# A change to a kernel

A Trainium2 kernel in Tile for eight cores. Each change is traced through the code before it is run; then its result is given, and at the end why.

## The inputs

From the reference program:

~~~python
D_MODEL = 1024
BATCH = 1
SEQ = 512
DEPTH = 1
DIFF_HEADS = 4
DIFF_HD = 64
DIFF_VD = 2 * DIFF_HD
DIFF_W = DIFF_HEADS * DIFF_VD
NSA_HEADS = 8
NSA_KV = 2
NSA_GQ = NSA_HEADS // NSA_KV
NSA_HD = 64
NSA_W = NSA_HEADS * NSA_HD
MIX_W = DIFF_W + NSA_W
CMP_LEN = 32
CMP_STRIDE = 16
CMP_HIDDEN = 256
SLC_BLOCK = 64
SLC_TOPK = 16
WINDOW = 512
Q_BLOCK = 128
SLC_Q_CHUNK = 64
N_BUCKETS = 32
MAX_DISTANCE = 128
N_BIAS_HEADS = DIFF_HEADS + NSA_HEADS
D_FF = -(-8 * D_MODEL // (3 * 256)) * 256
NSA_KV_W = NSA_KV * NSA_HD
N_IN = 3 * DIFF_HEADS * 2 * DIFF_HD + NSA_W + 6 * NSA_KV_W + 3 * NSA_HEADS
NEG = -1e30
EPS = 1e-6
kernel_name = "hymba_diff_nsa_block"
_drawn_inputs = setup_float32
def setup_float32(seed: int = 0) -> dict:
    key = jax.random.key(0)
    ks = jax.random.split(key, 24)
    f32 = jnp.float32
    nrm = lambda k, shape, s: (jax.random.normal(k, shape, f32) * s)
    gain = lambda k, shape: 1.0 + 0.05 * jax.random.normal(k, shape, f32)
    L = DEPTH
    return {
        "x": jax.random.normal(ks[0], (BATCH, SEQ, D_MODEL), f32),
        "norm1": gain(ks[1], (L, D_MODEL)),
        "w_in": nrm(ks[2], (L, D_MODEL, N_IN), D_MODEL ** -0.5),
        "lambda_q1": nrm(ks[3], (L, DIFF_HD), 0.1),
        "lambda_k1": nrm(ks[4], (L, DIFF_HD), 0.1),
        "lambda_q2": nrm(ks[5], (L, DIFF_HD), 0.1),
        "lambda_k2": nrm(ks[6], (L, DIFF_HD), 0.1),
        "diff_subln": gain(ks[7], (L, DIFF_VD)),
        "cmp_pos_k": nrm(ks[8], (L, CMP_LEN, NSA_HD), 0.5),
        "cmp_w1_k": nrm(ks[9], (L, CMP_LEN * NSA_HD, CMP_HIDDEN), (CMP_LEN * NSA_HD) ** -0.5),
        "cmp_w2_k": nrm(ks[10], (L, CMP_HIDDEN, NSA_HD), CMP_HIDDEN ** -0.5),
        "cmp_pos_v": nrm(ks[11], (L, CMP_LEN, NSA_HD), 0.5),
        "cmp_w1_v": nrm(ks[12], (L, CMP_LEN * NSA_HD, CMP_HIDDEN), (CMP_LEN * NSA_HD) ** -0.5),
        "cmp_w2_v": nrm(ks[13], (L, CMP_HIDDEN, NSA_HD), CMP_HIDDEN ** -0.5),
        "nsa_norm": gain(ks[14], (L, NSA_W)),
        "w_out": nrm(ks[15], (L, MIX_W, D_MODEL), MIX_W ** -0.5),
        "norm2": gain(ks[16], (L, D_MODEL)),
        "w_gate": nrm(ks[17], (L, D_MODEL, D_FF), D_MODEL ** -0.5),
        "w_up": nrm(ks[18], (L, D_MODEL, D_FF), D_MODEL ** -0.5),
        "w_down": nrm(ks[19], (L, D_FF, D_MODEL), D_FF ** -0.5),
        "rel_bias": nrm(ks[20], (N_BUCKETS, N_BIAS_HEADS), 0.5),
        "final_norm": gain(ks[21], (D_MODEL,)),
    }
def setup_float32(seed=0):
    import zlib
    import numpy as np
    out = dict(_drawn_inputs(seed))
    spreads = {}
    factors = {'lambda_q1': 4.361, 'lambda_k1': 3.167, 'lambda_q2': 8.0}
    for name, (base, spread) in spreads.items():
        noise = np.random.default_rng([zlib.crc32(name.encode()), seed]).standard_normal(out[name].shape)
        drawn = base * np.exp(spread * noise) if base else spread * noise
        out[name] = __import__('jax').numpy.asarray(drawn.astype(out[name].dtype))
    for name, factor in factors.items():
        out[name] = (out[name] * factor).astype(out[name].dtype)
    return out
def setup_inputs():
    return {k: jnp.asarray(v).astype(jnp.bfloat16) for k, v in setup_float32(0).items()}
~~~

## The kernel

This version passes the check below.

~~~python
import math
from contextlib import ExitStack
import ml_dtypes
import numpy as np
import concourse.bass as bass
from concourse.masks import make_identity
from concourse import mybir
AF = mybir.ActivationFunctionType
ALU = mybir.AluOpType
AX = mybir.AxisListType
BF = mybir.dt.bfloat16
F32 = mybir.dt.float32
C8 = ("core_a", "core_b", "hbm")
RG = [list(range(8))]
NEG = -1e30
EPS = 1e-6
def input_shard_spec():
    return {
        "cmp_w1_k": (None, None, C8),
        "cmp_w1_v": (None, None, C8),
        "w_gate": (None, None, C8),
        "w_up": (None, None, C8),
        "w_down": (None, C8, None),
    }
def _bucket(d):
    if d < 16:
        return d
    return min(31, 16 + int(math.log(d / 16) / math.log(8) * 16))
def _tables():
    eye = np.eye(128, dtype=np.float32)
    anti = eye[::-1].copy()
    t = np.arange(512).reshape(4, 128).T
    n = np.arange(32)
    ok = (n[None, None, :] * 16 + 31 <= t[:, :, None]) & (n < 31)
    cmask = np.where(ok, 0.0, NEG).astype(np.float32)
    has = (t >= 31).astype(np.float32)
    hot = np.zeros((128, 384), np.float32)
    for m in range(383):
        d = 255 - m
        if d < 0:
            hot[32, m] = NEG
        else:
            hot[_bucket(d), m] += 1.0
            hot[31, m] -= 1.0
    sel = np.zeros((128, 2, 32), np.float32)
    for p in range(128):
        for b in range(2):
            sel[p, b, b * 16 + p % 16] = 1.0
    selx = np.zeros((128, 2, 2, 32), np.float32)
    for hf in range(2):
        for bp in range(2):
            for m in range(32):
                selx[hf * 64 + bp * 32 + m, bp, hf, m] = 1.0
    cst = np.concatenate([anti, sel.reshape(128, 64), selx.reshape(128, 128), cmask.reshape(128, 128), has], axis=1)
    per = np.zeros((8, 128, 68), np.float32)
    for c in range(8):
        g = c // 4
        for d in range(64):
            per[c, g * 64 + d, d] = 1.0
        per[c, g * 64:(g + 1) * 64, 64] = 0.125
        per[c, :, 65] = 1.0 - (c % 2)
        per[c, :, 66] = -float(c % 2)
    i = np.arange(128)
    pair = np.concatenate([
        (i[:, None] % 64 == i[None, :64]),
        (i[:, None] % 32 == i[None, :] % 32),
        (i[:, None] % 64 == i[None, :] % 64) & (i[:, None] < 64),
        (i[:, None] % 64 == i[None, :] % 64),
    ], axis=1).astype(np.float32)
    b = ml_dtypes.bfloat16
    return hot[:33].astype(b), cst.astype(b), per.astype(b), pair
def kernel(tc, ins, outs):
    nc = tc.nc
    out = outs[0]
    hot_np, cst_np, per_np, pair_np = _tables()
    hot_d = nc.inline_tensor(hot_np, name="c_hot")
    cst_d = nc.inline_tensor(cst_np, name="c_cst")
    per_d = nc.inline_tensor(per_np, name="c_per")
    pair_d = nc.inline_tensor(pair_np, name="c_pair")
    PE, DVE, ACT, POOL, SP = nc.tensor, nc.vector, nc.scalar, nc.gpsimd, nc.sync
    with ExitStack() as es:
        sb = es.enter_context(tc.sbuf_pool(name="sb", bufs=1))
        wk = es.enter_context(tc.sbuf_pool(name="wk", bufs=3))
        pmm = es.enter_context(tc.psum_pool(name="pmm", bufs=4))
        ptp = es.enter_context(tc.psum_pool(name="ptp", bufs=2))
        po = es.enter_context(tc.psum_pool(name="po", bufs=2))
        dp = es.enter_context(tc.tile_pool(name="dr", bufs=1, space=bass.MemoryType.DRAM))
        kvT = sb.tile([128, 6, 512], BF, name="kvT")
        gall = sb.tile([64, 8, 64], BF, name="gall")
        dall = sb.tile([64, 8, 128], BF, name="dall")
        nall = sb.tile([64, 8, 64], BF, name="nall")
        hall = [sb.tile([128, 8, 4, 64], BF, name=f"hall{i}") for i in range(2)]
        rball = sb.tile([128, 8, 64], F32, name="rball")
        dr = [sb.tile([128, 2, 1024], BF, name=f"drr{z}") for z in range(2)]
        yall = [sb.tile([128, 2, 1024], BF, name=f"yall{z}") for z in range(2)]
        shared = [kvT, gall, dall, nall, hall[0], hall[1], rball, dr[0], dr[1], yall[0], yall[1]]
        ces = ExitStack()
        cc = ces.enter_context(tc.collective(replica_groups=RG, shared_outs=[t[:] for t in shared], sems=len(shared)))
        sem_of = {id(t): cc.sems[i] for i, t in enumerate(shared)}
        total = {}
        def send(dst_tile, dst, src, done=True, **kw):
            key = id(dst_tile)
            inc = cc.remote_dma_broadcast_einops(dst, src, remote_sem=sem_of[key], **kw)
            total[key] = total.get(key, 0) + inc
            if done:
                cc.wait_inc(sem_of[key], total[key], acquire=[dst_tile[:]])
        es.enter_context(tc.manual_schedule())
        xt = sb.tile([128, 4, 1024], BF, name="xt")
        xv = ins["x"][0].rearrange("(b p) d -> p b d", p=128)
        grow = sb.tile([8, 128], BF, name="grow")
        hot = sb.tile([33, 384], BF, name="hot_t")
        tab = sb.tile([33, 2], BF, name="tab")
        DVE.memset(tab[:], 1.0)
        ident = sb.tile([128, 128], BF, name="ident")
        make_identity(nc, ident[:])
        identf = sb.tile([128, 128], F32, name="identf")
        make_identity(nc, identf[:])
        nhalf = sb.tile([128, 64], F32, name="nhalf")
        DVE.memset(nhalf[:], -0.5)
        def filler(n, src, cols):
            scr = ptp.tile([128, 512], F32, name="tp")
            for _ in range(n):
                PE.matmul(scr[:, 0:cols], lhsT=ident[:], rhs=src[:, 0:cols], start=True, stop=True)
        SP.dma_start(out=xt[:, 0], in_=xv[:, 0])
        SP.dma_start(out=grow[:], in_=ins["norm1"][0].rearrange("(j p) -> j p", p=128))
        SP.dma_start(out=xt[:, 1], in_=xv[:, 1])
        SP.dma_start(out=hot[:], in_=hot_d[:, :])
        SP.dma_start(out=xt[:, 2], in_=xv[:, 2])
        SP.dma_start(out=xt[:, 3], in_=xv[:, 3])
        pid = SP.partition_id()
        w3 = ins["w_in"][0].rearrange("(a p) d -> p a d", p=128)
        SP.dma_start(out=tab[0:32, 0:1], in_=ins["rel_bias"][:, bass.ds(pid + 4, 1)])
        SP.dma_start(out=tab[0:32, 1:2], in_=ins["rel_bias"][:, bass.ds(pid // 2, 1)])
        wA = sb.tile([128, 8, 6, 16], BF, name="wA")
        srcA = w3[:, :, 2048:2816].rearrange("p a (u s) -> p a u s", u=6)[:, :, :, bass.ds(pid * 16, 16)]
        for u in range(6):
            SP.dma_start(out=wA[:, :, u], in_=srcA[:, :, u])
        wB = sb.tile([128, 8, 128], BF, name="wB")
        SP.dma_start(out=wB[:, :, 0:64], in_=w3[:, :, bass.ds(pid * 64, 64)])
        SP.dma_start(out=wB[:, :, 64:128], in_=w3[:, :, bass.ds(pid * 64 + 512, 64)])
        fs = sb.tile([2, 384], BF, name="fs")
        fd = dp.tile([2, 384], BF, name="fd")
        wV = sb.tile([128, 8, 131], BF, name="wV")
        wC = sb.tile([128, 8, 64], BF, name="wC")
        per = sb.tile([128, 68], BF, name="per")
        cst = sb.tile([128, 452], BF, name="cst")
        anti = cst[:, 0:128]
        sel = cst[:, 128:192].rearrange("p (b m) -> p b m", b=2)
        selx = cst[:, 192:320].rearrange("p (b h m) -> p b h m", b=2, h=2)
        cmask = cst[:, 320:448].rearrange("p (b n) -> p b n", b=4)
        hascmp = cst[:, 448:452]
        selg = per[:, 0:64]
        def rsqrt(dst, ss, n, scale, cols):
            tmp = wk.tile([128, 8], F32, name="rs_tmp")
            DVE.tensor_scalar(tmp[0:n, 0:cols], ss, scale, EPS, op0=ALU.mult, op1=ALU.add)
            POOL.tensor_tensor(dst, tmp[0:n, 0:cols], nhalf[0:n, 0:cols], op=ALU.pow)
        hT = sb.tile([128, 8, 512], BF, name="hT")
        ss1 = sb.tile([128, 4], F32, name="ss1")
        rs1 = sb.tile([128, 4], F32, name="rs1")
        g1f = sb.tile([128, 8], F32, name="g1f")
        tps = [[pmm.tile([128, 4, 256], BF, name="mm") for _ in range(2)] for _ in range(2)]
        filler(10, ident, 128)
        for b in range(4):
            for j in range(8):
                PE.transpose(tps[b // 2][j // 4][:, j % 4, (b % 2) * 128:(b % 2) * 128 + 128],
                             xt[:, b, j * 128:(j + 1) * 128], ident[:])
            if b == 0:
                pgn = ptp.tile([128, 8], BF, name="tp")
                PE.transpose(pgn[:], grow[:], ident[0:8, 0:8])
                DVE.tensor_copy(g1f[:], pgn[:])
            if b == 1:
                filler(1, xt[:, 0], 512)
            junk = wk.tile([128, 1024], BF, name="junk")
            ACT.activation(junk[:], xt[:, b], AF.Square, accum_out=ss1[:, b:b + 1])
            if b % 2:
                for j in range(8):
                    DVE.tensor_scalar(hT[:, j, (b // 2) * 256:(b // 2) * 256 + 256], tps[b // 2][j // 4][:, j % 4],
                                      g1f[:, j:j + 1], None, op0=ALU.mult)
                    if j == 1:
                        rsqrt(rs1[:, b - 1:b + 1], ss1[:, b - 1:b + 1], 128, 1.0 / 1024, 2)
        pF = ptp.tile([2, 384], F32, name="tp")
        PE.matmul(pF[:], lhsT=tab[:], rhs=hot[:], start=True, stop=True)
        ACT.copy(fs[:], pF[:])
        SP.dma_start(out=fd[:], in_=fs[:])
        SP.dma_start(out=wV[:, :, 0:128], in_=w3[:, :, bass.ds((pid // 2) * 128 + 1024, 128)])
        SP.dma_start(out=wV[:, :, 128:131], in_=w3[:, :, bass.ds(pid * 3 + 2816, 3)])
        SP.dma_start(out=wC[:], in_=w3[:, :, bass.ds(pid * 64 + 1536, 64)])
        SP.dma_start(out=per[:], in_=per_d[bass.ds(pid, 1), :, :].rearrange("o p c -> (o p) c"))
        SP.dma_start(out=cst[:], in_=cst_d[:, :])
        T3 = sb.tile([128, 2, 256], BF, name="T3")
        fa = fd[:]
        for i in (1, 0):
            SP.dma_start(out=T3[:, i, :],
                         in_=bass.AP(tensor=fa.tensor, offset=fa.offset + i * 384, ap=[[1, 128], [1, 256]]))
        w1 = sb.tile([128, 2, 16, 32], BF, name="w1")
        wo = sb.tile([128, 8, 1024], BF, name="wo")
        wos = ins["w_out"][0].rearrange("(j p) d -> p j d", p=128)
        wg = sb.tile([128, 8, 352], BF, name="wg")
        wgs = ins["w_gate"][0].rearrange("(j p) d -> p j d", p=128)
        wu = sb.tile([128, 8, 352], BF, name="wu")
        wus = ins["w_up"][0].rearrange("(j p) d -> p j d", p=128)
        wd = sb.tile([128, 3, 1024], BF, name="wd")
        wds = ins["w_down"][0, 0:256].rearrange("(k p) d -> p k d", p=128)
        xo = sb.tile([128, 512], BF, name="xo")
        pairm = sb.tile([128, 448], F32, name="pairm")
        gf = sb.tile([128, 256], BF, name="gf")
        big = [(wo[:, 2 * z:2 * z + 2], wos[:, 2 * z:2 * z + 2]) for z in range(4)]
        for z in range(2):
            big.append((wg[:, 4 * z:4 * z + 4], wgs[:, 4 * z:4 * z + 4]))
            big.append((wu[:, 4 * z:4 * z + 4], wus[:, 4 * z:4 * z + 4]))
        big += [(wd[:, 0], wds[:, 0]), (wd[:, 1], wds[:, 1]), (wd[0:96, 2], ins["w_down"][0, 256:352])]
        def prefetch(n=1):
            for _ in range(n):
                dst, src = big.pop(0)
                ix = (slice(0, 1),) + (0,) * (len(dst.shape) - 2) + (slice(0, 1),)
                DVE.memset(dst[ix], 0.0)
                SP.dma_start(out=dst, in_=src)
        def early_big(n):
            for _ in range(n):
                dst, src = big.pop(0)
                SP.dma_start(out=dst, in_=src)
        def late_small():
            xs = ins["x"][0].rearrange("(b s p) (h c) -> s h b p c", b=4, p=16, h=2)
            for h in range(2):
                SP.dma_start(out=xo[64 * h:64 * h + 64], in_=xs[bass.ds(pid, 1), h])
            SP.dma_start(out=pairm[:], in_=pair_d[:, :])
            for q in range(4):
                SP.dma_start(
                    out=gf[32 * q:32 * q + 32],
                    in_=ins["final_norm"][q * 256:(q + 1) * 256].rearrange("(o c) -> o c", o=1).to_broadcast([32, 256]),
                )
        perf = sb.tile([128, 4], F32, name="perf")
        filler(2, xt[:, 1], 512)
        pRB = ptp.tile([128, 512], F32, name="tp")
        for b in range(4):
            PE.matmul(pRB[:, b * 128:(b + 1) * 128], lhsT=rs1[:, b:b + 1].to_broadcast([128, 128]),
                      rhs=identf[:], start=True, stop=True)
        RB = sb.tile([128, 512], F32, name="RB")
        ACT.copy(RB[:], pRB[:])
        pA = pmm.tile([128, 512], F32, name="mm")
        for j in range(8):
            PE.matmul(pA[0:96], lhsT=wA[:, j].rearrange("p u s -> p (u s)"), rhs=hT[:, j, :],
                      start=(j == 0), stop=(j == 7))
        kvm = sb.tile([96, 512], BF, name="kvm")
        DVE.tensor_mul(kvm[:], pA[0:96], RB[0:96])
        send(kvT, kvT[:], kvm[:], repeat="R (u p) c -> S (R p) u c", sizes={"p": 16})
        DVE.memset(w1[0:1, 0, 0, 0:1], 0.0)
        SP.dma_start(out=w1[:, 0], in_=ins["cmp_w1_k"][0].rearrange("(j p) d -> p j d", p=128))
        SP.dma_start(out=w1[:, 1], in_=ins["cmp_w1_v"][0].rearrange("(j p) d -> p j d", p=128))
        pos = sb.tile([32, 2, 64], BF, name="pos")
        SP.dma_start(out=pos[:, 0, :], in_=ins["cmp_pos_k"][0])
        SP.dma_start(out=pos[:, 1, :], in_=ins["cmp_pos_v"][0])
        grow2 = sb.tile([13, 128], BF, name="grow2")
        gains = sb.tile([128, 13], F32, name="gains")
        SP.dma_start(out=grow2[0:8], in_=ins["norm2"][0].rearrange("(j p) -> j p", p=128))
        SP.dma_start(out=grow2[8:12], in_=ins["nsa_norm"][0].rearrange("(j p) -> j p", p=128))
        SP.dma_start(out=grow2[12:13], in_=ins["diff_subln"][0:1, :])
        lamv = sb.tile([128, 4, 64], BF, name="lamv")
        for i, nm in enumerate(["lambda_q1", "lambda_k1", "lambda_q2", "lambda_k2"]):
            SP.dma_start(out=lamv[:, i, :], in_=ins[nm][0:1, :].to_broadcast([128, 64]))
        w2 = sb.tile([64, 8, 64], BF, name="w2")
        SP.dma_start(out=w2[0:32], in_=ins["cmp_w2_k"][0].rearrange("(r p) d -> p r d", p=32))
        SP.dma_start(out=w2[32:64], in_=ins["cmp_w2_v"][0].rearrange("(r p) d -> p r d", p=32))
        early_big(2)
        pB = pmm.tile([128, 512], F32, name="mm")
        for j in range(8):
            PE.matmul(pB[:], lhsT=wB[:, j, :], rhs=hT[:, j, :], start=(j == 0), stop=(j == 7))
        dqT = sb.tile([64, 512], BF, name="dqT")
        dkT = sb.tile([64, 512], BF, name="dkT")
        DVE.scalar_tensor_tensor(dqT[:], pB[0:64], 0.125, RB[0:64], op0=ALU.mult, op1=ALU.mult)
        DVE.tensor_mul(dkT[:], pB[64:128], RB[64:128])
        vaug = sb.tile([128, 4, 129], BF, name="vaug")
        gates = sb.tile([128, 4, 3], F32, name="gates")
        DVE.memset(vaug[:, :, 128:129], 1.0)
        vn = sb.tile([128, 2, 4, 65], BF, name="vn")
        DVE.memset(vn[:, :, :, 64:65], 1.0)
        kcp = sb.tile([128, 2, 2, 272], BF, name="kcp")
        DVE.memset(kcp[:, :, :, 256:272], 0.0)
        def projV(z):
            pV = pmm.tile([128, 2, 131], F32, name="mm")
            for i in range(2):
                b = 2 * z + i
                for j in range(8):
                    PE.matmul(pV[:, i, :], lhsT=hT[:, j, b * 128:(b + 1) * 128], rhs=wV[:, j, :],
                              start=(j == 0), stop=(j == 7))
            for i in range(2):
                b = 2 * z + i
                ACT.activation(vaug[:, b, 0:128], pV[:, i, 0:128], AF.Copy, scale=rs1[:, b:b + 1])
                DVE.tensor_scalar(gates[:, b, :], pV[:, i, 128:131], rs1[:, b:b + 1], None, op0=ALU.mult)
            if z == 1:
                ACT.activation(gates[:], gates[:], AF.Tanh, scale=0.5)
        nqT = sb.tile([128, 512], BF, name="nqT")
        pCs = []
        def projC(part):
            if part == 0:
                pCs.append(pmm.tile([128, 512], F32, name="mm"))
            pC = pCs[0]
            for j in range(4 * part, 4 * part + 4):
                for z in range(2):
                    PE.matmul(pC[64 * z:64 * z + 64], lhsT=wC[:, j, :], rhs=hT[:, j, :], start=(j == 0), stop=(j == 7))
            if part == 1:
                DVE.tensor_copy(perf[:], per[:, 64:68])
                DVE.scalar_tensor_tensor(nqT[:], pC[:], perf[:, 0:1], RB[:], op0=ALU.mult, op1=ALU.mult)
                DVE.tensor_scalar(gates[:], gates[:], 0.5, 0.5, op0=ALU.mult, op1=ALU.add)
        lj = sb.tile([128, 64], F32, name="lj")
        ls = sb.tile([128, 4], F32, name="ls")
        coef = ls[:, 3:4]
        def lam_a():
            for i in range(2):
                DVE.scalar_tensor_tensor(lj[:], lamv[:, 2 * i, :], 1.0, lamv[:, 2 * i + 1, :], op0=ALU.mult,
                                         op1=ALU.mult, accum_out=ls[:, i:i + 1])
            ACT.activation(ls[:, 0:2], ls[:, 0:2], AF.Exp)
        def lam_b():
            DVE.tensor_sub(ls[:, 2:3], ls[:, 0:1], ls[:, 1:2])
            DVE.tensor_scalar(ls[:, 2:3], ls[:, 2:3], 0.2, perf[:, 2:3], op0=ALU.add, op1=ALU.mult)
            DVE.tensor_add(ls[:, 3:4], ls[:, 2:3], perf[:, 1:2])
        blocks = [("d", q) for q in range(4)] + [("s", q) for q in range(4)] + [("w", q) for q in (3, 2, 1, 0)]
        st = {}
        Od = [None, None]
        On = {}
        dout = sb.tile([128, 4, 128], BF, name="dout")
        acc = sb.tile([128, 4, 64], F32, name="acc")
        nout = sb.tile([128, 4, 64], BF, name="nout")
        def do_S(i):
            m, qi = blocks[i]
            qT, kT, ti = (dqT, dkT[:], 1) if m == "d" else (nqT, kvT[:, 2 if m == "s" else 4, :], 0)
            kl = (qi + 1) * 128
            S = pmm.tile([128, 512], F32, name="mm")
            PE.matmul(S[:, 0:kl], lhsT=qT[:, qi * 128:kl], rhs=kT[:, 0:kl], start=True, stop=False)
            lo = max(0, qi - 1) * 128
            w = kl - lo
            PE.matmul(S[:, lo:kl], lhsT=anti, rhs=T3[:, ti, 256 - w:256], start=False, stop=True)
            nm = wk.tile([128, 1], F32, name="nm")
            DVE.tensor_reduce(out=nm[:], in_=S[:, 0:kl], axis=AX.X, op=ALU.max, negate=True)
            st[i] = (S, nm)
        def do_exp(i):
            m, qi = blocks[i]
            kl = (qi + 1) * 128
            S, nm = st[i]
            P = wk.tile([128, 512], BF, name="P")
            ACT.activation(P[:, 0:kl], S[:, 0:kl], AF.Exp, bias=nm[:])
            st[i] = P
        def do_T(i):
            m, qi = blocks[i]
            kl = (qi + 1) * 128
            P = st[i]
            tp = ptp.tile([128, 512], BF, name="tp")
            for kj in range(qi + 1):
                PE.transpose(tp[:, kj * 128:(kj + 1) * 128], P[:, kj * 128:(kj + 1) * 128], ident[:])
            PT = wk.tile([128, 512], BF, name="PT")
            if qi == 3 or i == len(blocks) - 1:
                DVE.tensor_copy(PT[:, 0:kl], tp[:, 0:kl])
            else:
                ACT.copy(PT[:, 0:kl], tp[:, 0:kl])
            st[i] = PT
        def do_PV(i):
            m, qi = blocks[i]
            PT = st.pop(i)
            if m == "d":
                if qi % 2 == 0:
                    Od[qi // 2] = po.tile([128, 2, 129], F32, name="O")
                O, V, vw = Od[qi // 2][:, qi % 2, :], vaug, 129
            else:
                if m == "w" and qi == 0:
                    m = "w0"
                if m not in On:
                    On[m] = po.tile([128, 4, 65], F32, name="O")
                O, V, vw = On[m][:, qi, :], vn[:, 0 if m == "s" else 1], 65
            for kj in range(qi + 1):
                PE.matmul(O, lhsT=PT[:, kj * 128:(kj + 1) * 128], rhs=V[:, kj, 0:vw],
                          start=(kj == 0), stop=(kj == qi))
            if m == "s" and qi == 3:
                rc = wk.tile([128, 4], F32, name="rc4")
                DVE.reciprocal(rc[:], On["s"][:, :, 64])
                DVE.tensor_mul(rc[:], rc[:], gates[:, :, 1])
                DVE.tensor_mul(acc[:], On["s"][:, :, 0:64], rc[:].unsqueeze(2).to_broadcast([128, 4, 64]))
        def win_out(qs):
            O = On["w0" if qs[0] == 0 else "w"]
            lo, hi = qs[0], qs[-1] + 1
            rc = wk.tile([128, 4], F32, name="rcw")
            DVE.reciprocal(rc[:, lo:hi], O[:, lo:hi, 64])
            DVE.tensor_mul(rc[:, lo:hi], rc[:, lo:hi], gates[:, lo:hi, 2])
            for qi in qs:
                DVE.scalar_tensor_tensor(nout[:, qi, :], O[:, qi, 0:64], rc[:, qi:qi + 1], acc[:, qi, :],
                                         op0=ALU.mult, op1=ALU.add)
        gm = sb.tile([64, 64], BF, name="gm")
        cxs = {}
        def comp_copies():
            pp_ = ptp.tile([64, 2, 32], F32, name="tp")
            for i in range(2):
                PE.matmul(pp_[:, i, :], lhsT=pos[:, i, :], rhs=ident[0:32, 0:32], start=True, stop=True)
            ppv = pp_[:].rearrange("p i (j r) -> p i j r", r=2)
            for par in range(2):
                DVE.tensor_copy(kcp[par * 64:par * 64 + 64, :, 0, 256:272], ppv[:, :, :, par])
            n = 0
            for i in range(2):
                for g in range(2):
                    kv2 = kvT[g * 64:g * 64 + 64, i, :].rearrange("p (u r) -> p u r", r=2)
                    for par in range(2):
                        dst = kcp[par * 64:par * 64 + 64, i, g, 0:256]
                        if par == g:
                            POOL.tensor_copy(dst, kv2[:, :, par])
                        else:
                            DVE.tensor_copy(dst, kv2[:, :, par])
        def comp_mm():
            cps = po.tile([64, 2, 33], F32, name="O")
            for j in range(16):
                for i in range(2):
                    PE.matmul(cps[32 * i:32 * i + 32], lhsT=w1[:, i, j, :],
                              rhs=kcp[:, i, :, j:j + 257:8], start=(j == 0), stop=(j == 15))
            cb = sb.tile([64, 1], F32, name="cb")
            DVE.tensor_copy(cb[:], cps[:, 0, 32:33])
            cx = sb.tile([64, 2, 32], F32, name="cx")
            DVE.tensor_scalar(cx[:], cps[:, :, 0:32], cb[:], None, op0=ALU.add)
            cy = sb.tile([64, 2, 32], F32, name="cy")
            POOL.tensor_mul(cy[:], cx[:], cx[:])
            POOL.tensor_scalar(cy[:], cy[:], 0.044715, 1.0, op0=ALU.mult, op1=ALU.add)
            POOL.tensor_mul(cy[:], cy[:], cx[:])
            cxs["x"], cxs["y"] = cx, cy
        def comp_gelu():
            cx, cy = cxs["x"], cxs["y"]
            ACT.activation(cy[:], cy[:], AF.Tanh, scale=0.7978845608028654)
            POOL.tensor_scalar(cy[:], cy[:], 0.5, 0.5, op0=ALU.mult, op1=ALU.add)
            POOL.tensor_mul(gm[:], cy[:].rearrange("p g n -> p (g n)"), cx[:].rearrange("p g n -> p (g n)"))
            send(gall, gall[:], gm[:], repeat="R p f -> S p R f")
        def send_d():
            rc = wk.tile([128, 4], F32, name="rc")
            for z in range(2):
                DVE.reciprocal(rc[:, 2 * z:2 * z + 2], Od[z][:, :, 128])
            DVE.tensor_scalar(rc[:], rc[:], coef, None, op0=ALU.mult)
            for z in range(2):
                DVE.tensor_mul(dout[:, 2 * z:2 * z + 2, :], Od[z][:, :, 0:128],
                               rc[:, 2 * z:2 * z + 2].unsqueeze(2).to_broadcast([128, 2, 128]))
            send(dall, dall[:], dout[:], rearrange="R (S p) b c -> S (b p) R c", sizes={"p": 16})
        def make_vn():
            pv = pmm.tile([128, 2, 4, 64], F32, name="mm")
            for i, u in enumerate((3, 5)):
                for b in range(4):
                    PE.matmul(pv[:, i, b, :], lhsT=kvT[:, u, b * 128:(b + 1) * 128], rhs=selg, start=True, stop=True)
            ACT.copy(vn[:, :, :, 0:64], pv[:])
        kvc = sb.tile([128, 2, 32], BF, name="kvc")
        vc = sb.tile([32, 64], BF, name="vc")
        Pc = sb.tile([128, 4, 32], BF, name="Pc")
        rcc = sb.tile([128, 4], F32, name="rcc")
        def cmp_a():
            for i in range(2):
                pk = pmm.tile([128, 32], F32, name="mm")
                for g in range(2):
                    for r in range(8):
                        PE.matmul(pk[64 * g:64 * g + 64], lhsT=w2[32 * i:32 * i + 32, r, :],
                                  rhs=gall[32 * i:32 * i + 32, r, 32 * g:32 * g + 32],
                                  start=(r == 0), stop=(r == 7))
                DVE.tensor_copy(kvc[:, i, :], pk[:])
        def cmp_b():
            Sc = pmm.tile([128, 192], F32, name="mm")
            for b in range(4):
                PE.matmul(Sc[:, b * 32:b * 32 + 32], lhsT=nqT[:, b * 128:(b + 1) * 128], rhs=kvc[:, 0, :],
                          start=True, stop=True)
            PE.matmul(Sc[0:32, 128:192], lhsT=kvc[:, 1, :], rhs=selg, start=True, stop=True)
            sc = sb.tile([128, 4, 32], F32, name="sc")
            DVE.tensor_add(sc[:], Sc[:, 0:128].rearrange("p (b n) -> p b n", b=4), cmask)
            DVE.tensor_copy(vc[:], Sc[0:32, 128:192])
            mc = sb.tile([128, 4], F32, name="mc")
            DVE.tensor_reduce(out=mc[:], in_=sc[:], axis=AX.X, op=ALU.max)
            DVE.tensor_sub(sc[:], sc[:], mc[:].unsqueeze(2).to_broadcast([128, 4, 32]))
            cxs["sc"] = sc
        def cmp_c():
            ACT.activation(Pc[:], cxs["sc"][:], AF.Exp)
            DVE.tensor_reduce(out=rcc[:], in_=Pc[:], axis=AX.X, op=ALU.add)
            DVE.reciprocal(rcc[:], rcc[:])
            DVE.tensor_mul(rcc[:], rcc[:], gates[:, :, 0])
            DVE.tensor_mul(rcc[:], rcc[:], hascmp)
        def cmp_d():
            tpc = pmm.tile([32, 512], BF, name="mm")
            for b in range(4):
                PE.transpose(tpc[:, b * 128:(b + 1) * 128], Pc[:, b, :], ident[:])
            PcT = sb.tile([32, 512], BF, name="PcT")
            ACT.copy(PcT[:], tpc[:])
            cxs["PcT"] = PcT
        def cmp_e():
            PcT = cxs["PcT"]
            Oc = po.tile([128, 4, 64], F32, name="O")
            for b in range(4):
                PE.matmul(Oc[:, b, :], lhsT=PcT[:, b * 128:(b + 1) * 128], rhs=vc[:], start=True, stop=True)
            tcm = sb.tile([128, 4, 64], F32, name="tcm")
            DVE.tensor_mul(tcm[:], Oc[:], rcc[:].unsqueeze(2).to_broadcast([128, 4, 64]))
            POOL.tensor_add(acc[:], acc[:], tcm[:])
        gdf = sb.tile([128, 8], F32, name="gdf")
        oT = sb.tile([128, 8, 64], BF, name="oT")
        def mix_T(z, src):
            tpo = ptp.tile([128, 4, 64], BF, name="tp")
            for j in range(4):
                PE.transpose(tpo[:, j, :], src[:, j * 128:(j + 1) * 128], ident[0:64, 0:64])
            DVE.tensor_mul(oT[:, 4 * z:4 * z + 4, :], tpo[:],
                           gdf[:, 4 * z:4 * z + 4].unsqueeze(2).to_broadcast([128, 4, 64]))
        def mix_mm(z, px, c0, cw):
            for j in range(4 * z, 4 * z + 4):
                for hh in range(2):
                    PE.matmul(px[64 * hh:64 * hh + 64], lhsT=oT[:, j, :],
                              rhs=wo[:, j, hh * 512 + c0:hh * 512 + c0 + cw],
                              start=(j == 4 * z), stop=(j == 4 * z + 3))
        xd = sb.tile([128, 512], F32, name="xd")
        mix = sb.tile([64, 512], BF, name="mix")
        od = sb.tile([64, 4, 128], F32, name="od")
        def diff_a():
            pgn2 = ptp.tile([128, 13], BF, name="tp")
            PE.transpose(pgn2[:], grow2[:], ident[0:13, 0:13])
            DVE.tensor_copy(gains[:], pgn2[:])
            DVE.tensor_scalar(gdf[:, 0:4], gains[:, 12:13].to_broadcast([128, 4]), 0.8, None, op0=ALU.mult)
            DVE.tensor_copy(gdf[:, 4:8], gains[:, 8:12])
            DVE.tensor_add(od[:], dall[:, 0::2, :], dall[:, 1::2, :])
        def diff_b():
            ssd = sb.tile([64, 4], F32, name="ssd")
            jd = sb.tile([64, 128], F32, name="jd")
            for h in range(4):
                DVE.scalar_tensor_tensor(jd[:], od[:, h], 1.0, od[:, h], op0=ALU.mult, op1=ALU.mult,
                                         accum_out=ssd[:, h:h + 1])
            rsd = sb.tile([64, 4], F32, name="rsd")
            rsqrt(rsd[:], ssd[:], 64, 1.0 / 128, 4)
            POOL.tensor_mul(mix[:].rearrange("p (h v) -> p h v", h=4), od[:],
                            rsd[:].unsqueeze(2).to_broadcast([64, 4, 128]))
        def diff_c():
            mix_T(0, mix[:])
        pxd = []
        def diff_d():
            pxd.append(pmm.tile([128, 512], F32, name="mm"))
            mix_mm(0, pxd[0], 0, 512)
        projV(0)
        do_S(0)
        do_S(1)
        projV(1)
        do_exp(0)
        projC(0)
        after = {
            0: [lambda: projC(1), comp_copies],
            1: [comp_mm, lam_a, prefetch],
            2: [make_vn, comp_gelu, lam_b, prefetch],
            3: [late_small],
            4: [send_d, prefetch],
            5: [cmp_a, prefetch],
            6: [cmp_b, prefetch],
            7: [cmp_c, diff_a, prefetch],
            8: [cmp_d, diff_b, prefetch],
            9: [cmp_e, prefetch],
            10: [prefetch, diff_c],
            11: [diff_d],
        }
        nb = len(blocks)
        for i in range(nb + 1):
            if i + 2 < nb:
                do_S(i + 2)
            if i + 1 < nb:
                do_exp(i + 1)
            if i < nb:
                do_T(i)
            if i >= 1:
                do_PV(i - 1)
            if i == nb - 1:
                win_out((1, 2, 3))
            for f in after.get(i, []):
                f()
        win_out((0,))
        send(nall, nall[:], nout[:], rearrange="R (S p) b c -> S (b p) R c", sizes={"p": 16})
        DVE.tensor_add(xd[:], pxd[0][:], xo[:])
        filler(2, wo[:, 0], 512)
        ssn = sb.tile([64, 1], F32, name="ssn")
        jn = sb.tile([64, 512], F32, name="jn")
        nv = nall[:].rearrange("p r c -> p (r c)")
        mix_T(1, nv)
        filler(1, wo[:, 0], 384)
        ACT.activation(jn[:], nv, AF.Square, accum_out=ssn[:])
        pdup = po.tile([128, 1], F32, name="O")
        rsn = sb.tile([128, 1], F32, name="rsn")
        x2b = sb.tile([128, 512], BF, name="x2b")
        g2v = gains[:, 0:8].rearrange("p (a j) -> p j a", a=2)
        h2T = [sb.tile([128, 2, 2, 64], BF, name=f"h2T{i}") for i in range(2)]
        rb2 = sb.tile([128, 64], F32, name="rb2")
        pxn = [pmm.tile([128, 256], F32, name="mm") for _ in range(2)]
        for i in range(2):
            mix_mm(1, pxn[i], 256 * i, 256)
            if i == 0:
                PE.matmul(pdup[:], lhsT=pairm[0:64, 192:320], rhs=ssn[:], start=True, stop=True)
                rsqrt(rsn[:], pdup[:], 128, 1.0 / 512, 1)
        filler(1, wo[:, 0], 256)
        for i in range(2):
            cs = slice(256 * i, 256 * i + 256)
            DVE.scalar_tensor_tensor(x2b[:, cs], pxn[i][:], rsn[:], xd[:, cs], op0=ALU.mult, op1=ALU.add)
            tph = ptp.tile([128, 2, 2, 64], BF, name="tp")
            for j in range(2):
                PE.transpose(tph[:, j].rearrange("p a r -> p (a r)"),
                             x2b[:, i * 256 + j * 128:i * 256 + j * 128 + 128], ident[:])
            DVE.tensor_mul(h2T[i][:], tph[:], g2v[:, 2 * i:2 * i + 2].unsqueeze(3).to_broadcast([128, 2, 2, 64]))
            send(hall[i], hall[i][:].rearrange("p r k c -> p r (k c)"), h2T[i][:].rearrange("p j a c -> p (j a c)"),
                 repeat="R p f -> S p R f")
        filler(3, wo[:, 0], 512)
        ssr = sb.tile([128, 1], F32, name="ssr")
        jr = sb.tile([128, 512], F32, name="jr")
        ACT.activation(jr[:], x2b[:], AF.Square, accum_out=ssr[:])
        pq = po.tile([128, 1], F32, name="O")
        PE.matmul(pq[:], lhsT=pairm[:, 320:448], rhs=ssr[:], start=True, stop=True)
        filler(2, wo[:, 0], 512)
        rr2 = sb.tile([128, 1], F32, name="rr2")
        rsqrt(rr2[:], pq[:], 128, 1.0 / 1024, 1)
        pr = po.tile([128, 64], F32, name="O")
        PE.matmul(pr[:], lhsT=rr2[0:64].to_broadcast([64, 128]), rhs=pairm[0:64, 0:64], start=True, stop=True)
        filler(3, wo[:, 0], 512)
        DVE.tensor_copy(rb2[:], pr[:])
        send(rball, rball[:], rb2[:], repeat="R p f -> S p R f")
        RB2 = sb.tile([128, 512], F32, name="RB2")
        DVE.tensor_copy(RB2[:].rearrange("p (b r q) -> p b r q", b=4, r=8),
                        rball[:].rearrange("p r (b q) -> p b r q", b=4))
        ffT = sb.tile([128, 3, 512], BF, name="ffT")
        MW = (128, 128, 96)
        def ffn_mm(pt, w, m, half):
            for k in range(4):
                c = (k % 2) * 4 + 2 * half + k // 2
                PE.matmul(pt[0:MW[m]], lhsT=w[:, c, m * 128:m * 128 + MW[m]],
                          rhs=hall[half][:, :, k, :].rearrange("p r (b q) -> p b r q", b=4),
                          start=(half == 0 and k == 0), stop=(half == 1 and k == 3))
        for m in range(3):
            mw = MW[m]
            pool, nm = (pmm, "mm") if m < 2 else (po, "O")
            pg = pool.tile([128, 512], F32, name=nm)
            pu = pool.tile([128, 512], F32, name=nm)
            gs = wk.tile([128, 512], F32, name="gs")
            sg = wk.tile([128, 512], F32, name="sg")
            s2 = wk.tile([128, 512], F32, name="s2")
            if m == 0:
                for half in range(2):
                    ffn_mm(pg, wg, m, half)
                    ffn_mm(pu, wu, m, half)
            else:
                for half in range(2):
                    ffn_mm(pg, wg, m, half)
            DVE.tensor_mul(gs[0:mw], pg[0:mw], RB2[0:mw])
            ACT.activation(sg[0:mw], gs[0:mw], AF.Silu)
            DVE.tensor_mul(s2[0:mw], sg[0:mw], RB2[0:mw])
            if m > 0:
                for half in range(2):
                    ffn_mm(pu, wu, m, half)
            DVE.tensor_mul(ffT[0:mw, m, :], s2[0:mw], pu[0:mw])
        dn = [sb.tile([128, 2, 1024], BF, name=f"dn{z}") for z in range(2)]
        y = [sb.tile([128, 256], BF, name=f"y{z}") for z in range(2)]
        ov = out[0].rearrange("(b p) d -> p b d", p=128)
        def down(z):
            pds = [(i, hh, pmm.tile([128, 512], F32, name="mm")) for i in range(2) for hh in range(2)]
            for ks in (((0, 1), (2,)) if z == 0 else ((0, 1, 2),)):
                for (i, hh, pd) in pds:
                    b = 2 * z + i
                    for k in ks:
                        kw = MW[k]
                        PE.matmul(pd[:], lhsT=ffT[0:kw, k, b * 128:(b + 1) * 128],
                                  rhs=wd[0:kw, k, hh * 512:(hh + 1) * 512], start=(k == 0), stop=(k == 2))
            for (i, hh, pd) in pds:
                if hh == 0:
                    DVE.tensor_copy(dn[z][:, i, 0:512], pd[:])
                else:
                    ACT.copy(dn[z][:, i, 512:1024], pd[:])
                    send(dr[z], dr[z][:, i], dn[z][:, i], done=(i == 1),
                         rearrange="R (S p) c -> S (R p) c", sizes={"p": 16})
        def final(z):
            py = po.tile([128, 256], F32, name="O")
            for q in range(4):
                o = py[32 * q:32 * q + 32]
                PE.matmul(o, lhsT=selx[:, z, q // 2, :], rhs=x2b[:, (q % 2) * 256:(q % 2) * 256 + 256],
                          start=True, stop=False)
                for i in range(2):
                    PE.matmul(o, lhsT=sel[:, i, :], rhs=dr[z][:, i, q * 256:(q + 1) * 256],
                              start=False, stop=(i == 1))
            ss3 = sb.tile([128, 1], F32, name=f"ss3{z}")
            j3 = sb.tile([128, 256], F32, name=f"j3{z}")
            ACT.activation(j3[:], py[:], AF.Square, accum_out=ss3[:])
            p3 = ptp.tile([128, 1], F32, name="tp")
            PE.matmul(p3[:], lhsT=pairm[:, 64:192], rhs=ss3[:], start=True, stop=True)
            rr3 = sb.tile([128, 1], F32, name=f"rr3{z}")
            rsqrt(rr3[:], p3[:], 128, 1.0 / 1024, 1)
            DVE.scalar_tensor_tensor(y[z][:], py[:], rr3[:], gf[:], op0=ALU.mult, op1=ALU.mult)
            for q in range(4):
                send(yall[z], yall[z][:, :, q * 256:(q + 1) * 256], y[z][32 * q:32 * q + 32], done=(q == 3),
                     repeat="R (b p) f -> S (R p) b f", sizes={"p": 16})
        down(0)
        down(1)
        final(0)
        final(1)
        ces.close()
        for z in range(2):
            SP.dma_start(out=ov[:, 2 * z:2 * z + 2], in_=yall[z][:])
~~~

## The check

Each version is built for the chip and then run in the instruction-level simulator with its race detector on. The run must end, and the outputs must be finite and agree with the reference within bounds. A version can fail by a data race, a semaphore race, a deadlock, NaN or inf, wrong values, a read of memory that it has not written, or a refusal by the build. The simulator fills memory that was never written with NaN and refuses most reads of bytes that still belong to an earlier tile. Tile gives a tile its slot at its first write; tiles of one tag take their slots in the order in which the code first writes them, while other ready work may be reordered; a deadlock over slots is found when the kernel is built.

## Change 1, to the kernel above

~~~diff
--- before.py
+++ after.py
@@ -121,6 +121,9 @@
             scr = ptp.tile([128, 512], F32, name="tp")
             for _ in range(n):
                 PE.matmul(scr[:, 0:cols], lhsT=ident[:], rhs=src[:, 0:cols], start=True, stop=True)
+        apid = ACT.partition_id()
+        ACT.dma_start(out=tab[0:32, 0:1], in_=ins["rel_bias"][:, bass.ds(apid + 4, 1)])
+        ACT.dma_start(out=tab[0:32, 1:2], in_=ins["rel_bias"][:, bass.ds(apid // 2, 1)])
         SP.dma_start(out=xt[:, 0], in_=xv[:, 0])
         SP.dma_start(out=grow[:], in_=ins["norm1"][0].rearrange("(j p) -> j p", p=128))
         SP.dma_start(out=xt[:, 1], in_=xv[:, 1])
@@ -129,8 +132,6 @@
         SP.dma_start(out=xt[:, 3], in_=xv[:, 3])
         pid = SP.partition_id()
         w3 = ins["w_in"][0].rearrange("(a p) d -> p a d", p=128)
-        SP.dma_start(out=tab[0:32, 0:1], in_=ins["rel_bias"][:, bass.ds(pid + 4, 1)])
-        SP.dma_start(out=tab[0:32, 1:2], in_=ins["rel_bias"][:, bass.ds(pid // 2, 1)])
         wA = sb.tile([128, 8, 6, 16], BF, name="wA")
         srcA = w3[:, :, 2048:2816].rearrange("p a (u s) -> p a u s", u=6)[:, :, :, bass.ds(pid * 16, 16)]
         for u in range(6):
@@ -250,18 +251,19 @@
         pos = sb.tile([32, 2, 64], BF, name="pos")
         SP.dma_start(out=pos[:, 0, :], in_=ins["cmp_pos_k"][0])
         SP.dma_start(out=pos[:, 1, :], in_=ins["cmp_pos_v"][0])
+        w2 = sb.tile([64, 8, 64], BF, name="w2")
+        SP.dma_start(out=w2[0:32], in_=ins["cmp_w2_k"][0].rearrange("(r p) d -> p r d", p=32))
+        SP.dma_start(out=w2[32:64], in_=ins["cmp_w2_v"][0].rearrange("(r p) d -> p r d", p=32))
+        early_big(1)
         grow2 = sb.tile([13, 128], BF, name="grow2")
         gains = sb.tile([128, 13], F32, name="gains")
         SP.dma_start(out=grow2[0:8], in_=ins["norm2"][0].rearrange("(j p) -> j p", p=128))
         SP.dma_start(out=grow2[8:12], in_=ins["nsa_norm"][0].rearrange("(j p) -> j p", p=128))
         SP.dma_start(out=grow2[12:13], in_=ins["diff_subln"][0:1, :])
-        lamv = sb.tile([128, 4, 64], BF, name="lamv")
+        lamv = sb.tile([64, 4], BF, name="lamv")
         for i, nm in enumerate(["lambda_q1", "lambda_k1", "lambda_q2", "lambda_k2"]):
-            SP.dma_start(out=lamv[:, i, :], in_=ins[nm][0:1, :].to_broadcast([128, 64]))
-        w2 = sb.tile([64, 8, 64], BF, name="w2")
-        SP.dma_start(out=w2[0:32], in_=ins["cmp_w2_k"][0].rearrange("(r p) d -> p r d", p=32))
-        SP.dma_start(out=w2[32:64], in_=ins["cmp_w2_v"][0].rearrange("(r p) d -> p r d", p=32))
-        early_big(2)
+            SP.dma_start(out=lamv[:, i:i + 1], in_=ins[nm][0].rearrange("(p o) -> p o", o=1))
+        early_big(1)
         pB = pmm.tile([128, 512], F32, name="mm")
         for j in range(8):
             PE.matmul(pB[:], lhsT=wB[:, j, :], rhs=hT[:, j, :], start=(j == 0), stop=(j == 7))
@@ -302,14 +304,16 @@
                 DVE.tensor_copy(perf[:], per[:, 64:68])
                 DVE.scalar_tensor_tensor(nqT[:], pC[:], perf[:, 0:1], RB[:], op0=ALU.mult, op1=ALU.mult)
                 DVE.tensor_scalar(gates[:], gates[:], 0.5, 0.5, op0=ALU.mult, op1=ALU.add)
-        lj = sb.tile([128, 64], F32, name="lj")
+        lj = sb.tile([64, 2], F32, name="lj")
+        ones = sb.tile([64, 128], F32, name="ones")
+        POOL.memset(ones[:], 1.0)
         ls = sb.tile([128, 4], F32, name="ls")
         coef = ls[:, 3:4]
         def lam_a():
-            for i in range(2):
-                DVE.scalar_tensor_tensor(lj[:], lamv[:, 2 * i, :], 1.0, lamv[:, 2 * i + 1, :], op0=ALU.mult,
-                                         op1=ALU.mult, accum_out=ls[:, i:i + 1])
-            ACT.activation(ls[:, 0:2], ls[:, 0:2], AF.Exp)
+            DVE.tensor_mul(lj[:], lamv[:, 0::2], lamv[:, 1::2])
+            pl = pmm.tile([128, 2], F32, name="mm")
+            PE.matmul(pl[:], lhsT=ones[:], rhs=lj[:], start=True, stop=True)
+            ACT.activation(ls[:, 0:2], pl[:], AF.Exp)
         def lam_b():
             DVE.tensor_sub(ls[:, 2:3], ls[:, 0:1], ls[:, 1:2])
             DVE.tensor_scalar(ls[:, 2:3], ls[:, 2:3], 0.2, perf[:, 2:3], op0=ALU.add, op1=ALU.mult)
@@ -484,7 +488,7 @@
                 PE.matmul(Oc[:, b, :], lhsT=PcT[:, b * 128:(b + 1) * 128], rhs=vc[:], start=True, stop=True)
             tcm = sb.tile([128, 4, 64], F32, name="tcm")
             DVE.tensor_mul(tcm[:], Oc[:], rcc[:].unsqueeze(2).to_broadcast([128, 4, 64]))
-            POOL.tensor_add(acc[:], acc[:], tcm[:])
+            DVE.tensor_add(acc[:], acc[:], tcm[:])
         gdf = sb.tile([128, 8], F32, name="gdf")
         oT = sb.tile([128, 8, 64], BF, name="oT")
         def mix_T(z, src):
@@ -528,22 +532,22 @@
         projV(0)
         do_S(0)
         do_S(1)
+        do_exp(0)
         projV(1)
-        do_exp(0)
-        projC(0)
+        comp_copies()
         after = {
-            0: [lambda: projC(1), comp_copies],
-            1: [comp_mm, lam_a, prefetch],
-            2: [make_vn, comp_gelu, lam_b, prefetch],
-            3: [late_small],
-            4: [send_d, prefetch],
+            0: [lambda: projC(0)],
+            1: [lambda: projC(1), comp_mm],
+            2: [make_vn, comp_gelu, prefetch],
+            3: [lam_a, late_small],
+            4: [lam_b, send_d, prefetch],
             5: [cmp_a, prefetch],
-            6: [cmp_b, prefetch],
-            7: [cmp_c, diff_a, prefetch],
-            8: [cmp_d, diff_b, prefetch],
+            6: [cmp_b, diff_a, prefetch],
+            7: [cmp_c, diff_b, prefetch],
+            8: [cmp_d, prefetch],
             9: [cmp_e, prefetch],
-            10: [prefetch, diff_c],
-            11: [diff_d],
+            10: [prefetch],
+            11: [diff_c],
         }
         nb = len(blocks)
         for i in range(nb + 1):
@@ -561,8 +565,8 @@
                 f()
         win_out((0,))
         send(nall, nall[:], nout[:], rearrange="R (S p) b c -> S (b p) R c", sizes={"p": 16})
+        diff_d()
         DVE.tensor_add(xd[:], pxd[0][:], xo[:])
-        filler(2, wo[:, 0], 512)
         ssn = sb.tile([64, 1], F32, name="ssn")
         jn = sb.tile([64, 512], F32, name="jn")
         nv = nall[:].rearrange("p r c -> p (r c)")
@@ -592,23 +596,10 @@
             DVE.tensor_mul(h2T[i][:], tph[:], g2v[:, 2 * i:2 * i + 2].unsqueeze(3).to_broadcast([128, 2, 2, 64]))
             send(hall[i], hall[i][:].rearrange("p r k c -> p r (k c)"), h2T[i][:].rearrange("p j a c -> p (j a c)"),
                  repeat="R p f -> S p R f")
-        filler(3, wo[:, 0], 512)
+        filler(4, wo[:, 0], 512)
         ssr = sb.tile([128, 1], F32, name="ssr")
         jr = sb.tile([128, 512], F32, name="jr")
         ACT.activation(jr[:], x2b[:], AF.Square, accum_out=ssr[:])
-        pq = po.tile([128, 1], F32, name="O")
-        PE.matmul(pq[:], lhsT=pairm[:, 320:448], rhs=ssr[:], start=True, stop=True)
-        filler(2, wo[:, 0], 512)
-        rr2 = sb.tile([128, 1], F32, name="rr2")
-        rsqrt(rr2[:], pq[:], 128, 1.0 / 1024, 1)
-        pr = po.tile([128, 64], F32, name="O")
-        PE.matmul(pr[:], lhsT=rr2[0:64].to_broadcast([64, 128]), rhs=pairm[0:64, 0:64], start=True, stop=True)
-        filler(3, wo[:, 0], 512)
-        DVE.tensor_copy(rb2[:], pr[:])
-        send(rball, rball[:], rb2[:], repeat="R p f -> S p R f")
-        RB2 = sb.tile([128, 512], F32, name="RB2")
-        DVE.tensor_copy(RB2[:].rearrange("p (b r q) -> p b r q", b=4, r=8),
-                        rball[:].rearrange("p r (b q) -> p b r q", b=4))
         ffT = sb.tile([128, 3, 512], BF, name="ffT")
         MW = (128, 128, 96)
         def ffn_mm(pt, w, m, half):
@@ -626,7 +617,20 @@
             sg = wk.tile([128, 512], F32, name="sg")
             s2 = wk.tile([128, 512], F32, name="s2")
             if m == 0:
-                for half in range(2):
+                ffn_mm(pg, wg, m, 0)
+                pq = po.tile([128, 1], F32, name="O")
+                PE.matmul(pq[:], lhsT=pairm[:, 320:448], rhs=ssr[:], start=True, stop=True)
+                rr2 = sb.tile([128, 1], F32, name="rr2")
+                rsqrt(rr2[:], pq[:], 128, 1.0 / 1024, 1)
+                ffn_mm(pu, wu, m, 0)
+                pr = po.tile([128, 64], F32, name="O")
+                PE.matmul(pr[:], lhsT=rr2[0:64].to_broadcast([64, 128]), rhs=pairm[0:64, 0:64], start=True, stop=True)
+                DVE.tensor_copy(rb2[:], pr[:])
+                send(rball, rball[:], rb2[:], repeat="R p f -> S p R f")
+                RB2 = sb.tile([128, 512], F32, name="RB2")
+                DVE.tensor_copy(RB2[:].rearrange("p (b r q) -> p b r q", b=4, r=8),
+                                rball[:].rearrange("p r (b q) -> p b r q", b=4))
+                for half in range(1, 2):
                     ffn_mm(pg, wg, m, half)
                     ffn_mm(pu, wu, m, half)
             else:
~~~

### Trace

1. The diff in order.
 a. The two `rel_bias` loads into `tab` move from SP to the head of the ACT queue, with `apid = ACT.partition_id()`.
 b. `w2` loads move ahead of `grow2`. `early_big(2)` splits into two `early_big(1)`. `lamv` becomes [64, 4] BF, one column per vector.
 c. `lj` becomes [64, 2] F32; `ones` [64, 128] F32 is new; `lam_a` takes a `pmm` tile `pl` [128, 2] and a matmul.
 d. The `acc` addition in `cmp_e` moves from POOL to DVE.
 e. `do_exp(0)` precedes `projV(1)`; `comp_copies()` runs before the loop; `projC(0)` enters the loop; the `after` table is rewritten.
 f. `diff_d()` moves behind the `nall` send; one filler goes.
 g. The second norm (`pq`, `rr2`, `pr`, `rball`, `RB2`) moves inside the FFN's m = 0 branch; fillers change.

2. Hunk a. Is `tab` ordered? `DVE.memset(tab[:], 1.0)` is written earlier, the two ACT loads overwrite rows 0 to 31, and `PE.matmul(pF[:], lhsT=tab[:], ...)` reads later. These are dependencies on one tile, and Tile generates their semaphores. Row 32 keeps 1.0 for the NEG row of `hot`. The columns are `apid + 4` (4 to 11) and `apid // 2` (0 to 3), inside 12. The Trainium skill's DMA page makes ACT a legal HWDGE issuer, and neither load casts or transposes.

3. Hunks b and c. Each source `ins[nm][0]` has 64 elements and is viewed as [64, 1], matching `lamv[:, i:i + 1]`. The old products were q1·k1 and q2·k2. `lamv[:, 0::2]` is (q1, q2), `lamv[:, 1::2]` is (k1, k2), so `lj` columns hold the right pairs. With `ones` as stationary operand, K = 64, M = 128, N = 2: every partition of `pl` gets both sums. Both operands are F32, start at partition 0, and the output is 8 bytes of one bank. `POOL.memset(ones[:], 1.0)` writes all of `ones` before the use. `ls[:, 0:2]` is then written by ACT from PSUM. `lam_b` at 4 reads `perf`, written by `projC(1)` at 1, and precedes `send_d`, which reads `coef`. The values hold.

4. Could the `mm` slots (four) deadlock? Before the loop: `pV` z=0, S0, S1, then exp(0) frees S0, then `pV` z=1. Trip 0: S2 comes while S1 is live; exp(1) frees S1; `projC(0)` takes `pC`. Trip 1: S3 with S2 and `pC`, three live; exp(2) frees S2, `projC(1)` frees `pC`. Trip 2: S4 with S3, then `pv` with S4. Trip 3: S5, then `pl`. Trip 11 takes none; `pxd[0]` comes after the loop and is read by the `xd` addition before the two `pxn` tiles. Three at most are needed up to the two `pxn` tiles, so no cycle there.

5. `po` has two slots. Od[0] is first written at trip 1, `cps` follows in the same trip and is freed by the `cx` operation. Od[1] comes at trip 3, and both end in `send_d` at 4, before On["s"] at trip 5. On["s"] ends at trip 8, On["w"] starts at 9, and `Oc` is the second at 9. `win_out((1, 2, 3))` frees On["w"] before w0 at trip 12. In m = 0, `pq` and `pr` take two slots, both read before the m = 2 pair. Closed by those reads.

6. Are the delayed producers still early enough? `nqT` is written at the end of trip 1 and first read by `do_S(4)` in trip 2. `vn` is filled at 2 and read by PV(4) at 5. `kcp` is complete before the loop, including its memsets; `kvT` was waited for inside `send`. `gates` gets its 0.5 scaling at 1, and its first use is at 8. `diff_a` at 6 follows the `dall` wait issued at 4; `diff_b` at 7 precedes `diff_c` at 11. `xo` is loaded at 3.

7. Hunk d: `acc` and `tcm` are SBUF F32, legal for DVE; `win_out` reads later.

8. Hunk g: `ssr` is written before the branch, `rr2` feeds `pr`, and `rb2` feeds the send before `RB2` is formed. The first `RB2` reader, the `gs` multiply, stands after the whole `if`. The open accumulations of `pg` and `pu` lie in tiles of other banks than `pq` and `pr`, so no start flag clears their bits.

9. Prefetch count. `big` holds 4 pieces of `wo`, 2 × 2 pieces of `wg` and `wu`, and 3 pieces of `wd`: 11. The old table called `prefetch` at 1, 2, 4, 5, 6, 7, 8, 9, 10, nine times, plus `early_big(2)`: 11. The new table calls it at 2, 4, 5, 6, 7, 8, 9, 10, eight times. The two `early_big(1)` calls still make two. Is the missing one made up elsewhere? `late_small` pops nothing, and no line after the loop touches `big`. So 10 pieces are loaded.

10. The pops go from the front. Early: `wo` 0:2 and 2:4. Trips 2 and 4: the rest of `wo`. Trips 5 to 8: `wg`, `wu`, `wg`, `wu`. Trip 9: `wd[:, 0]`; trip 10: `wd[:, 1]`. The entry left is `(wd[0:96, 2], ins["w_down"][0, 256:352])`. Its memset of one element is inside `prefetch` too, so nothing at all writes `wd[0:96, 2]`.

11. Is it read? In `down`, k runs over 0, 1, 2, and k = 2 has `kw = 96` with `rhs=wd[0:kw, k, hh * 512:(hh + 1) * 512]`. Each matmul of `down(0)`'s second group, (2,), reads 96 partitions × 512 unwritten elements. The tile has its slot from the earlier pieces, but these bytes hold the simulator's NaN fill. Unless the read is refused, NaN would enter `pd`, `dn`, `dr` and the outputs.

12. Ranking. No slot cycle or unordered access was found earlier in the program. The unwritten third of `wd` is certain on every schedule, and is first met at the k = 2 matmuls of `down(0)`. The forecast is failure by a read of memory never written, with NaN as its visible trail.

Verdict before the run: it reads memory that it has not written, or goes out of bounds (chance of passing: 3 in 100).

### Result

The version read memory that it had not written, or went out of bounds.

~~~text
concourse.bass_interp.WorkerFailure: Worker process crashed during simulation: 1 (exit code 1), 2 (exit code 1), 4 (exit code 1), 6 (exit code 1)
Worker 1 raised RuntimeError: Attempt to read data for sbuf tensor wd_274 (id: 46) accessed memory that's uninitialized
(The other workers' errors are in this exception's `raised`, and on stderr.)
~~~

## Trying a fix

Step 9 of the trace found this fault and step 10 names the piece: the message's `wd_274` is the tile `wd`, whose third slice no `prefetch` loads. A repair can supply the eleventh pop; trip 1, where the rewritten `after` table dropped it, restores the old count.

~~~diff
--- before.py
+++ after.py
@@ -538,5 +538,5 @@
         after = {
             0: [lambda: projC(0)],
-            1: [lambda: projC(1), comp_mm],
+            1: [lambda: projC(1), comp_mm, prefetch],
             2: [make_vn, comp_gelu, prefetch],
             3: [lam_a, late_small],
~~~

Two early pops and nine in the table make 11, the length of `big`, so the last pop loads `wd[0:96, 2]` and no pop meets an empty list. The added pop takes no PSUM slot, and its one-element memset and load touch a part of `wo` first read after the loop. The remaining risk is a fault behind the old crash; the slots and dependencies of the moved second norm and the late `diff_d` traced clean. Chance of passing: 90 in 100.

The patched version passed the check.

The patched version passed; it was not run on a chip. The added `prefetch` itself loads `wo[:, 4:6]`; it moves each later piece one call ahead, so that the call in trip 10 now issues the missing load of `wd[0:96, 2]`. The patch thus cures the fault: it adds no order beyond that load's own and gives up no part of the change. Widening one `early_big(1)` to `early_big(2)` would also reach 11 pops. The moved norm, the late `diff_d` and the ACT loads passed together; no run tested them alone.

## Why change 1 failed

The rule that decides the case is that memory must be written before it is read; it comes from the simulator's check. The missing load comes from the code. Before the change, `early_big(2)` and nine calls of `prefetch` emptied `big`, so all its pieces were loaded. On a chip (not run) the matmul would multiply by leftover SBUF bytes instead of the last 96 rows of this core's `w_down` share, so results would be harmed.

The trace in hindsight. The forecast was right, and by the real cause: steps 9 to 11 decided it, and the recount agrees.

Step 6 is false in "its first use is at 8": `cmp_c`, in trip 7, already reads `gates[:, :, 0]`. The scaling at trip 1 still precedes it. Also in step 6, "`kvT` was waited for inside `send`": `cc.wait_inc` only declares the count, and the later reads of the `acquire=` buffer wait. The same holds for "the `dall` wait issued at 4".

Step 11 left open whether the read is refused or NaN spreads; the message settles that it is refused, so step 12's "NaN as its visible trail" was wrong. The patched version keeps the `mm` and `po` slot order, the ACT loads and the moved norm, so no fault in them showed in the simulator. No step rested on a left-out line.

To carry over. When a change re-tables calls that each pop one load from a shared list, count the pops against the list's length, and find which entry is last and who reads it.
